# A change to a kernel

A Trainium2 kernel in Tile for eight cores. Each change is traced through the code before it is run; then its result is given, and at the end why.

## The reference

~~~python
import jax, jax.numpy as jnp
from jax import lax
import numpy as np
D_MODEL = 2048
BATCH = 1
SEQ = 256
DEPTH = 1
CHUNK = 64
Q_BLOCK = 128
CONV_WIDTH = D_MODEL // 2
CONV_GROUPS = 8
CONV_K = 3
V_DIM = 128
N_HEADS = (D_MODEL - CONV_WIDTH) // V_DIM
QK_NOPE = 128
QK_ROPE = 64
Q_RANK = 768
KV_RANK = 512
ATTN_WIDTH = N_HEADS * V_DIM
MIX_WIDTH = CONV_WIDTH + ATTN_WIDTH
IN_WIDTH = 3 * CONV_WIDTH + Q_RANK + KV_RANK + QK_ROPE
D_FF = 4 * D_MODEL
ROPE_THETA = 10000.0
EPS = 1e-6
NEG_INF = -1e30
kernel_name = "hybrid_conv_mla_sandwich_block"
def rms_norm(x, g):
    x32 = x.astype(jnp.float32)
    y = x32 * lax.rsqrt(jnp.mean(x32 * x32, axis=-1, keepdims=True) + EPS)
    return (y * g.astype(jnp.float32)).astype(x.dtype)
def group_rms_norm(x, g, n_groups):
    b, s, w = x.shape
    y = rms_norm(x.reshape(b, s, n_groups, w // n_groups), g.reshape(n_groups, w // n_groups))
    return y.reshape(b, s, w)
def apply_rope(x, cos, sin):
    x32 = x.astype(jnp.float32)
    x1, x2 = jnp.split(x32, 2, axis=-1)
    return jnp.concatenate([x1 * cos - x2 * sin, x2 * cos + x1 * sin], axis=-1).astype(x.dtype)
def short_conv_causal(u, w):
    rhs = w[:, None, :].astype(u.dtype)
    return lax.conv_general_dilated(
        u, rhs, window_strides=(1,), padding=[(CONV_K - 1, 0)],
        dimension_numbers=("NWC", "WIO", "NWC"), feature_group_count=u.shape[-1])
def chunk_causal_mla(q_nope, q_rope, k_nope, k_rope, v):
    s_len = q_nope.shape[1]
    scale = (QK_NOPE + QK_ROPE) ** -0.5
    chunk_id = jnp.arange(s_len) // CHUNK
    outs = []
    for start in range(0, s_len, Q_BLOCK):
        end = start + Q_BLOCK
        s = (jnp.einsum("bqhd,bkhd->bhqk", q_nope[:, start:end], k_nope[:, :end],
                        preferred_element_type=jnp.float32)
             + jnp.einsum("bqhr,bkr->bhqk", q_rope[:, start:end], k_rope[:, :end],
                          preferred_element_type=jnp.float32)) * scale
        visible = chunk_id[None, :end] <= chunk_id[start:end, None]
        s = jnp.where(visible, s, NEG_INF)
        p = jax.nn.softmax(s, axis=-1).astype(v.dtype)
        outs.append(jnp.einsum("bhqk,bkhd->bqhd", p, v[:, :end]))
    return jnp.concatenate(outs, axis=1)
def hybrid_mixer(h, w_in, conv_w, q_norm_g, w_uq, kv_norm_g, w_ukv, conv_out_g, attn_out_g, w_o):
    b, s, _ = h.shape
    proj = h @ w_in
    cuts = np.cumsum([CONV_WIDTH, CONV_WIDTH, CONV_WIDTH, Q_RANK, KV_RANK]).tolist()
    u, gate_b, gate_c, c_q, c_kv, k_rope_raw = jnp.split(proj, cuts, axis=-1)
    y_conv = gate_b * short_conv_causal(gate_c * u, conv_w)
    y_conv = group_rms_norm(y_conv, conv_out_g, CONV_GROUPS)
    q = (rms_norm(c_q, q_norm_g) @ w_uq).reshape(b, s, N_HEADS, QK_NOPE + QK_ROPE)
    q_nope, q_rope = q[..., :QK_NOPE], q[..., QK_NOPE:]
    kv = (rms_norm(c_kv, kv_norm_g) @ w_ukv).reshape(b, s, N_HEADS, QK_NOPE + V_DIM)
    k_nope, v = kv[..., :QK_NOPE], kv[..., QK_NOPE:]
    pos = jnp.arange(s, dtype=jnp.float32)
    inv_freq = jnp.power(ROPE_THETA, -jnp.arange(0, QK_ROPE, 2, dtype=jnp.float32) / QK_ROPE)
    ang = pos[:, None] * inv_freq[None, :]
    cos, sin = jnp.cos(ang), jnp.sin(ang)
    q_rope = apply_rope(q_rope, cos[None, :, None, :], sin[None, :, None, :])
    k_rope = apply_rope(k_rope_raw, cos[None], sin[None])
    o = chunk_causal_mla(q_nope, q_rope, k_nope, k_rope, v)
    y_attn = group_rms_norm(o.reshape(b, s, ATTN_WIDTH), attn_out_g, N_HEADS)
    return jnp.concatenate([y_conv, y_attn], axis=-1) @ w_o
def setup_float32(seed: int = 0) -> dict:
    key = jax.random.key(0)
    ks = jax.random.split(key, 17)
    def w(k, shape, fan_in):
        return jax.random.normal(k, shape, jnp.float32) * (fan_in ** -0.5)
    def gain(k, n):
        return 1.0 + 0.05 * jax.random.normal(k, (DEPTH, n), jnp.float32)
    return {
        "x": jax.random.normal(ks[0], (BATCH, SEQ, D_MODEL), jnp.float32),
        "pre_mix_g": gain(ks[1], D_MODEL),
        "w_in": w(ks[2], (DEPTH, D_MODEL, IN_WIDTH), D_MODEL),
        "conv_w": w(ks[3], (DEPTH, CONV_K, CONV_WIDTH), CONV_K),
        "q_norm_g": gain(ks[4], Q_RANK),
        "w_uq": w(ks[5], (DEPTH, Q_RANK, N_HEADS * (QK_NOPE + QK_ROPE)), Q_RANK),
        "kv_norm_g": gain(ks[6], KV_RANK),
        "w_ukv": w(ks[7], (DEPTH, KV_RANK, N_HEADS * (QK_NOPE + V_DIM)), KV_RANK),
        "conv_out_g": gain(ks[8], CONV_WIDTH),
        "attn_out_g": gain(ks[9], ATTN_WIDTH),
        "w_o": w(ks[10], (DEPTH, MIX_WIDTH, D_MODEL), MIX_WIDTH),
        "post_mix_g": gain(ks[11], D_MODEL),
        "pre_mlp_g": gain(ks[12], D_MODEL),
        "w_up": w(ks[13], (DEPTH, D_MODEL, D_FF), D_MODEL),
        "w_down": w(ks[14], (DEPTH, D_FF, D_MODEL), D_FF),
        "post_mlp_g": gain(ks[15], D_MODEL),
    }
def reference_float32(x, pre_mix_g, w_in, conv_w, q_norm_g, w_uq, kv_norm_g, w_ukv, conv_out_g,
              attn_out_g, w_o, post_mix_g, pre_mlp_g, w_up, w_down, post_mlp_g):
    for l in range(DEPTH):
        h = rms_norm(x, pre_mix_g[l])
        y = hybrid_mixer(h, w_in[l], conv_w[l], q_norm_g[l], w_uq[l], kv_norm_g[l], w_ukv[l],
                         conv_out_g[l], attn_out_g[l], w_o[l])
        x = x + rms_norm(y, post_mix_g[l])
        h = rms_norm(x, pre_mlp_g[l])
        m = jnp.square(jax.nn.relu(h @ w_up[l])) @ w_down[l]
        x = x + rms_norm(m, post_mlp_g[l])
    return x
_drawn_inputs = setup_float32
def setup_float32(seed=0):
    import zlib
    import numpy as np
    out = dict(_drawn_inputs(seed))
    spreads = {}
    factors = {}
    for name, (base, spread) in spreads.items():
        noise = np.random.default_rng([zlib.crc32(name.encode()), seed]).standard_normal(out[name].shape)
        drawn = base * np.exp(spread * noise) if base else spread * noise
        out[name] = __import__('jax').numpy.asarray(drawn.astype(out[name].dtype))
    for name, factor in factors.items():
        out[name] = (out[name] * factor).astype(out[name].dtype)
    return out
def setup_inputs():
    return {k: jnp.asarray(v).astype(jnp.bfloat16) for k, v in setup_float32(0).items()}
def reference(**inputs):
    out = reference_float32(**{k: v.astype(jnp.float32) for k, v in inputs.items()})
    return jax.tree.map(lambda v: v.astype(jnp.bfloat16), out)
~~~

## The kernel

This version passes the check below.

~~~python
import contextlib
import math
import numpy as np
import ml_dtypes
import concourse.bass as bass
from concourse import mybir
BF = mybir.dt.bfloat16
F32 = mybir.dt.float32
ACTF = mybir.ActivationFunctionType
ALU = mybir.AluOpType
AX = mybir.AxisListType
ET = mybir.EngineType
ALL = ("core_a", "core_b", "hbm")
EPS = 1e-6
def input_shard_spec():
    return {
        "conv_w": (None, None, ALL),
        "w_ukv": (None, None, ALL),
        "conv_out_g": (None, ALL),
        "attn_out_g": (None, ALL),
        "w_o": (None, None, ALL),
        "post_mix_g": (None, ALL),
        "w_up": (None, None, ALL),
        "w_down": (None, ALL, None),
    }
def _consts():
    lay = {}
    parts = {0: [], 1: []}
    pos = [0, 0]
    def put(g, name, arr):
        r, c = arr.shape
        a = np.zeros((128, c), np.float32)
        a[:r] = arr
        parts[g].append(a)
        lay[name] = (g, pos[g], pos[g] + c, r)
        pos[g] += c
    p = np.arange(256, dtype=np.float32)
    inv = np.power(np.float32(10000.0), -np.arange(0, 64, 2, dtype=np.float32) / np.float32(64.0)).astype(np.float32)
    ang = p[None, :] * inv[:, None]
    cos, sin = np.cos(ang), np.sin(ang)
    cos64 = np.concatenate([cos, cos], 0)
    sin64 = np.concatenate([-sin, sin], 0)
    put(0, "cosd", np.concatenate([cos64, cos64], 0))
    put(0, "sind", np.concatenate([sin64, sin64], 0))
    sw = np.zeros((128, 135), np.float32)
    for r in range(8):
        for t in range(16):
            sw[16 * r + t, 7 + 8 * t] = 1
    q = np.arange(128)
    put(1, "selw", sw)
    put(1, "sel2", (q[:, None] // 8 == q[None, :] // 8).astype(np.float32))
    put(1, "e16", (q[:, None] // 8 == np.arange(16)[None, :]).astype(np.float32))
    f = np.zeros((16, 256), np.float32)
    f[0:16:2, 0:128] = 1.0
    f[1:16:2, 128:256] = 1.0
    sc = np.zeros((8, 84, 2), np.float32)
    cbs = [np.concatenate(parts[g], 1).astype(ml_dtypes.bfloat16) for g in range(2)]
    mk = np.zeros((8, 84, 4), np.float32)
    for c in range(8):
        for j in range(2):
            for q in range(84):
                g = 168 * c + 84 * j + q
                mk[c, q, 2 * j + 0] = g < 768
                mk[c, q, 2 * j + 1] = 768 <= g < 1280
                sc[c, q, j] = 768 ** -0.5 if g < 768 else 512 ** -0.5
    return cbs, lay, f.astype(ml_dtypes.bfloat16), sc, mk.astype(ml_dtypes.bfloat16)
def kernel(tc, ins, outs):
    nc = tc.nc
    cb_np, lay, f_np, sc_np, mk_np = _consts()
    d_id = nc.inline_tensor(np.eye(128, dtype=np.float32).astype(ml_dtypes.bfloat16), name="c_ident")
    d_cb = [nc.inline_tensor(cb_np[g], name=f"c_bf{g}") for g in range(2)]
    d_sqk = nc.inline_tensor(f_np, name="c_sqk")
    d_sc = nc.inline_tensor(sc_np, name="c_sc")
    d_mk = nc.inline_tensor(mk_np, name="c_mk")
    out = outs[0]
    x = ins["x"]
    G8 = [list(range(8))]
    def sync_dep(a, b):
        tc.add_manual_dep(a.ins, b.ins.name, mybir.DependencyInfo(mybir.DependencyClass.Sync, mybir.DependencyReason.DATA), reason="pace")
    with contextlib.ExitStack() as stack:
        sb = stack.enter_context(tc.sbuf_pool(name="sb", bufs=1))
        pp = stack.enter_context(tc.psum_pool(name="ps", bufs=1))
        early = contextlib.ExitStack()
        cur = [early.enter_context(tc.sbuf_pool(name="early", bufs=1))]
        def M(name, shape, dt=BF):
            return sb.tile(shape, dt, name=name)
        def S(name, shape, dt=BF, tag=None):
            return cur[0].tile(shape, dt, name=name, tag=tag or name)
        def P(b, shape, dt=F32):
            return pp.tile(shape, dt, name=f"bk{b}", tag=f"bk{b}")
        cg = [M(f"cg{h}", [84, 8, 2, 128]) for h in range(2)]
        sg = [M(f"sg{h}", [16, 256]) for h in range(2)]
        cvg = [M(f"cvg{h}", [128, 8, 128]) for h in range(2)]
        atg = [M(f"atg{h}", [128, 8, 128]) for h in range(2)]
        yga = [M(f"yga{h}", [128, 8, 128]) for h in range(2)]
        yg = [M(f"yg{h}", [128, 8, 128]) for h in range(2)]
        ysg = [M(f"ysg{h}", [8, 128], F32) for h in range(2)]
        yo = M("yo", [128, 8, 64])
        mr_ = [[M(f"mr{h}{j}", [128, 512]) for j in range(4)] for h in range(2)]
        og = M("og", [128, 2, 8, 256])
        recvs = [*cg, *sg, *cvg, *atg, *yga, *yg, *ysg, yo, *mr_[0], *mr_[1], og]
        stack.enter_context(tc.manual_schedule(engines={ET.PE, ET.DVE, ET.Activation, ET.Pool, ET.SP}))
        ones = M("ones", [128, 128])
        nc.gpsimd.memset(ones[:], 1.0)
        cc = stack.enter_context(tc.collective(replica_groups=G8, shared_outs=[t[:] for t in recvs], sems=19))
        sems = list(cc.sems)
        ident = M("ident", [128, 128])
        grow1 = S("grow1", [16, 128])
        nc.scalar.dma_start(out=ident[:], in_=d_id[:, :])
        xs = [S(f"x{h}", [128, 2048]) for h in range(2)]
        def ld_x(h, q, eng=nc.sync):
            eng.dma_start(out=xs[h][:, q * 1024:(q + 1) * 1024], in_=x[0, h * 128:(h + 1) * 128, q * 1024:(q + 1) * 1024])
        ld_x(0, 1)
        nc.sync.dma_start(out=grow1[:], in_=ins["pre_mix_g"][0, :].rearrange("(k p) -> k p", p=128))
        ld_x(0, 0, nc.scalar)
        ld_x(1, 1, nc.scalar)
        nc.scalar.preload_act_table_set("natural_log_exp_and_others")
        pid = nc.sync.partition_id()
        pidv = nc.vector.partition_id()
        chain = []
        def ld(o, i, depth=4):
            d = nc.sync.dma_start(out=o, in_=i)
            if len(chain) >= depth:
                sync_dep(d, chain[-depth])
            chain.append(d)
            return d
        wc = S("wc", [128, 16, 256])
        for q in (3, 0, 1, 2):
            if q == 1:
                ld_x(1, 0)
            nc.sync.dma_start(out=wc[:, q * 4:(q + 1) * 4, :], in_=ins["w_in"][0, q * 512:(q + 1) * 512, bass.ds(pid * 168 + 2984, 256)].rearrange("(k p) f -> p k f", p=128))
        mk = S("mk", [84, 4])
        nc.sync.dma_start(out=mk[:], in_=d_mk[bass.ds(pid, 1), :, :].rearrange("o p f -> (o p) f"))
        sqs = S("sqs", [84, 2], F32)
        nc.sync.dma_start(out=sqs[:], in_=d_sc[bass.ds(pid, 1), :, :].rearrange("o p f -> (o p) f"))
        wq = S("wq", [84, 10, 256])
        wkv = S("wkv", [84, 7, 256])
        wv = S("wv", [128, 16, 3, 128])
        def ld_wv(j, q):
            return ld(wv[:, q * 4:(q + 1) * 4, j, :], ins["w_in"][0, q * 512:(q + 1) * 512, bass.ds(pid * 128 + 1024 * j, 128)].rearrange("(k p) f -> p k f", p=128))
        wv_ld = {}
        wv_ld[2, 0] = ld_wv(2, 0)
        wv_ld[2, 1] = ld_wv(2, 1)
        ld(wkv[:, 1:6, :], ins["w_ukv"][0, 72:492, :].rearrange("(k p) f -> p k f", p=84))
        cb = [M(f"cb{g}", [128, cb_np[g].shape[1]]) for g in range(2)]
        ld(cb[0][:], d_cb[0][:, :])
        sqk = M("sqk", [16, 256])
        nc.sync.dma_start(out=sqk[:], in_=d_sqk[:, :])
        nc.gpsimd.memset(wq[:, 9, :], 0.0)
        nc.sync.dma_start(out=wq[0:12, 9, 0:192], in_=ins["w_uq"][0, 756:768, bass.ds(pid * 192, 192)])
        wq_ld = ld(wq[:, 0:9, :], ins["w_uq"][:, :, :].flatten()[bass.ds(pid * 192, 756 * 1536)].rearrange("(k p f) -> p k f", p=84, f=1536)[:, :, 0:256])
        for j in (2, 0, 1):
            for q in range(4):
                if (j, q) not in wv_ld:
                    wv_ld[j, q] = ld_wv(j, q)
        wo = M("wo", [128, 16, 256])
        for q in (2, 3, 0, 1):
            wo_ld = ld(wo[:, q * 4:(q + 1) * 4, :], ins["w_o"][0, q * 512:(q + 1) * 512, :].rearrange("(k p) f -> p k f", p=128))
        wup_ld = []
        wup = M("wup", [128, 16, 1024])
        kord = [*range(0, 16, 2), *range(1, 16, 2)]
        for n, q in enumerate(kord):
            wup_ld.append(ld(wup[:, q:(q + 1), :], ins["w_up"][0, q * 128:(q + 1) * 128, :].rearrange("(k p) f -> p k f", p=128)))
            if n == 15:
                ld(cb[1][:], d_cb[1][:, :])
                xo = M("xo", [128, 2, 256])
                for h in range(2):
                    nc.sync.dma_start(out=xo[:, h, :], in_=x[0, bass.ds(pid * 16 + 128 * h, 16), :].rearrange("t (j f) -> (t j) f", j=8))
                gpost = M("gpost", [128, 256])
                nc.sync.dma_start(out=gpost[:], in_=ins["post_mlp_g"][0, :].rearrange("(j f) -> j f", j=8).unsqueeze(0).broadcast_to([16, 8, 256]))
        wdn = M("wdn", [128, 8, 2048])
        eps = M("eps", [128, 1], F32)
        nc.gpsimd.memset(eps[:], EPS)
        eps2 = M("eps2", [128, 1], F32)
        nc.gpsimd.memset(eps2[:], EPS * EPS)
        lsc = M("lsc", [128, 1], F32)
        nc.gpsimd.memset(lsc[:], 0.5 * math.log(1.0 / 192.0))
        grow2 = S("grow2", [24, 128])
        nc.gpsimd.memset(grow2[:], 0.0)
        grq = S("grq", [1, 1344])
        nc.gpsimd.memset(grq[:, 1280:1344], 1.0)
        nc.gpsimd.dma_start(out=grq[:, 0:768], in_=ins["q_norm_g"][:, :])
        nc.gpsimd.dma_start(out=grq[:, 768:1280], in_=ins["kv_norm_g"][:, :])
        nc.gpsimd.dma_start(out=grow2[0:16, :], in_=ins["pre_mlp_g"][0, :].rearrange("(k p) -> k p", p=128))
        nc.gpsimd.dma_start(out=grow2[16:18, :], in_=ins["post_mix_g"][0, :].rearrange("(k p) -> k p", p=128))
        nc.gpsimd.dma_start(out=grow2[18:19, :], in_=ins["conv_out_g"][:, :])
        nc.gpsimd.dma_start(out=grow2[19:20, :], in_=ins["attn_out_g"][:, :])
        nc.gpsimd.dma_start(out=grow2[20:23, :], in_=ins["conv_w"][0, :, :])
        identf = M("identf", [128, 128], F32)
        nc.gpsimd.tensor_copy(identf[:], ident[:])
        nc.gpsimd.memset(wkv[:, 0, :], 0.0)
        nc.gpsimd.memset(wkv[:, 6, :], 0.0)
        nc.gpsimd.dma_start(out=wkv[12:84, 0, :], in_=ins["w_ukv"][0, 0:72, :])
        nc.gpsimd.dma_start(out=wkv[0:20, 6, :], in_=ins["w_ukv"][0, 492:512, :])
        onesf = M("onesf", [8, 128], F32)
        nc.gpsimd.memset(onesf[:], 1.0)
        dsw = S("dsw", [84, 256])
        nc.gpsimd.tensor_copy(dsw[:, 0:128].rearrange("p (h j) -> p h j", h=2), ident[0:84, 20:84].unsqueeze(1).broadcast_to([84, 2, 64]))
        dv = dsw[:, 128:256].rearrange("p (h j) -> p h j", h=2)
        for j in range(2):
            nc.gpsimd.tensor_copy(dv[:, :, 32 * j:32 * j + 32], ident[0:84, 52 - 32 * j:84 - 32 * j].unsqueeze(1).broadcast_to([84, 2, 32]))
        mlr = M("mlr", [1, 384])
        nc.gpsimd.memset(mlr[:], 0.0)
        nc.gpsimd.memset(mlr[:, 0:64], 1.0)
        nc.gpsimd.memset(mlr[:, 320:384], -1e30)
        def C(name):
            g, a, b, r = lay[name]
            return cb[g][:r, a:b]
        cnt = [0]
        def rsqrt(o, i, scale, n=128, bias=None, p0=0, mid=None):
            cnt[0] += 1
            t = S(f"lnt{cnt[0]}", [128, o.shape[-1]], F32, tag="lnt%d_%d" % (o.shape[-1], cnt[0] % 2))
            nc.scalar.activation(t[p0:p0 + n, :], i, ACTF.Ln, bias=eps[p0:p0 + n, :], scale=scale)
            if mid is not None:
                mid()
            if bias is None:
                nc.scalar.activation(o, t[p0:p0 + n, :], ACTF.Exp, scale=-0.5)
            else:
                nc.scalar.activation(o, t[p0:p0 + n, :], ACTF.Exp, scale=-0.5, bias=bias)
        groups = {}
        def bc(dst, src, pat, kind="repeat", group=None, last=True):
            g = groups.get(group) or [sems.pop(0), 0, []]
            if group:
                groups[group] = g
            g[1] += cc.remote_dma_broadcast_einops(dst, src, remote_sem=g[0], **{kind: pat})
            g[2].append(dst)
            if last:
                cc.wait_inc(g[0], g[1], acquire=g[2])
        def warm(b, n, w=128):
            pw = P(b, [128, 128])
            for _ in range(n):
                nc.tensor.matmul(pw[:, 0:w], ones[:], ones[:, 0:w], start=True, stop=True)
        warm(6, 24)
        gps = P(7, [128, 16], BF)
        nc.tensor.transpose(gps[:], grow1[:], ident[0:16, 0:16])
        gA = M("gA", [128, 16], F32)
        nc.vector.tensor_copy(gA[:], gps[:])
        ssx = [S(f"ssx{h}", [128, 1], F32) for h in range(2)]
        ssxa = [S(f"ssxa{h}", [128, 1], F32) for h in range(2)]
        hT = S("hT", [128, 16, 256])
        xg2 = M("xg2", [128, 16, 256])
        junk = [wdn[:, h, :] for h in range(2)]
        tb = [P(b, [128, 4, 256], BF) for b in range(4)]
        gq1 = S("gq1", [1, 168])
        gc = S("gc", [84, 2], F32)
        gB = M("gB", [128, 24], F32)
        def hsl(h):
            return slice(h * 128, (h + 1) * 128)
        def tr(h, b):
            hs = hsl(h)
            for k in range(4):
                kt = 4 * b + k
                nc.tensor.transpose(tb[b][:, k, hs], xs[h][:, kt * 128:(kt + 1) * 128], ident[:])
            if b == 2 or (b == 1 and h == 1):
                for k in range(4):
                    kt = 4 * b + k
                    nc.scalar.activation(hT[:, kt, hs], tb[b][:, k, hs], ACTF.Copy, scale=gA[:, kt:kt + 1])
            else:
                nc.vector.tensor_tensor(hT[:, 4 * b:4 * b + 4, hs], tb[b][:, :, hs], gA[:, 4 * b:4 * b + 4].unsqueeze(2).broadcast_to([128, 4, 128]), ALU.mult)
        def sqx(h, fs, acc):
            nc.scalar.activation(junk[h][:, fs], xs[h][:, fs], ACTF.Square, accum_out=acc[:])
        pc = [P(4 + h, [84, 2, 128]) for h in range(2)]
        def c_mm(h, q):
            for k in range(4 * q, 4 * q + 4):
                for j in range(2):
                    nc.tensor.matmul(pc[h][:, j, :], wc[:, k, 88 + 84 * j:172 + 84 * j], hT[:, k, hsl(h)], start=(k == 12 and j == 0), stop=(k == 11), skip_group_check=True)
        for b in (2, 3, 0, 1):
            tr(0, b)
        sqx(0, slice(1024, 2048), ssxa[0])
        c_mm(0, 3)
        tr(1, 2)
        tr(1, 3)
        warm(6, 5)
        c_mm(0, 0)
        nc.vector.tensor_copy(gq1[:], grq[:, bass.ds(pidv * 168, 168)])
        tr(1, 0)
        tr(1, 1)
        sqx(0, slice(0, 1024), ssx[0])
        nc.gpsimd.tensor_add(ssx[0][:], ssx[0][:], ssxa[0][:])
        c_mm(1, 3)
        nc.vector.scalar_tensor_tensor(junk[1][:, 1024:2048], xs[1][:, 1024:2048], 1.0, xs[1][:, 1024:2048], ALU.mult, ALU.mult, accum_out=ssxa[1][:])
        gps2 = P(7, [128, 2], F32)
        for j in range(2):
            nc.tensor.matmul(gps2[0:84, j:j + 1], gq1[0:1, 84 * j:84 * j + 84], ones[0:1, 0:1], start=True, stop=True)
        nc.vector.tensor_copy(gc[:], gps2[0:84, 0:2])
        c_mm(0, 1)
        Rp = [None, None]
        R = [S(f"R{h}", [128, 128], F32) for h in range(2)]
        def r_chain(h):
            Rp[h] = P(3 if h == 0 else 7, [128, 128])
            nc.tensor.matmul(Rp[h][:], ssx[h][:].broadcast_to([128, 128]), identf[:], start=True, stop=True)
        er = [S(f"er{h}", [1, 128]) for h in range(2)]
        def r_evac(h):
            rsqrt(R[h][:], Rp[h][:], 1.0 / 2048)
        def er_evac(h):
            nc.vector.tensor_scalar(er[h][:], Rp[h][0:1, :], EPS / 2048, None, ALU.mult)
        c_mm(0, 2)
        gps3 = P(6, [128, 24], BF)
        nc.tensor.transpose(gps3[:], grow2[:], ident[0:24, 0:24])
        c_mm(1, 0)
        c_mm(1, 1)
        c_mm(1, 2)
        def xg2_evac(b, k0=0, k1=4):
            nc.vector.tensor_tensor(xg2[:, 4 * b + k0:4 * b + k1, :], tb[b][:, k0:k1, :], gB[:, 4 * b + k0:4 * b + k1].unsqueeze(2).broadcast_to([128, k1 - k0, 256]), ALU.mult)
        cs = [S(f"cs{h}", [84, 2, 128]) for h in range(2)]
        csq = [S(f"csq{h}", [84, 2, 128]) for h in range(2)]
        ssl = [S(f"ssl{h}", [2, 2, 128]) for h in range(2)]
        pss = [None, None]
        for h in range(2):
            for j in range(2):
                if h == 0:
                    g = nc.vector.tensor_scalar(cs[h][:, j, :], pc[h][:, j, :], gc[:, j:j + 1], None, ALU.mult)
                else:
                    g = nc.scalar.activation(cs[h][:, j, :], pc[h][:, j, :], ACTF.Copy, scale=gc[:, j:j + 1])
            if h == 0:
                sync_dep(wq_ld, g)
            bc(cg[h][:].rearrange("p r j f -> p r (j f)"), cs[h][:].rearrange("p j f -> p (j f)"), "R p f -> S p R f", group="c1" if h else None, last=not h)
            for j in range(2):
                nc.scalar.activation(csq[h][:, j, :], pc[h][:, j, :], ACTF.Square, scale=sqs[:, j:j + 1])
        def ss_mk(h):
            pss[h] = P(7, [2, 128])
            for j in range(2):
                nc.tensor.matmul(pss[h][:], mk[:, 2 * j:2 * j + 2], csq[h][:, j, :], start=(j == 0), stop=(j == 1))
        def ss_send(h):
            nc.vector.tensor_copy(ssl[h][:, 0, :], pss[h][:])
            g = nc.vector.tensor_sub(ssl[h][:, 1, :], pss[h][:], ssl[h][:, 0, :])
            bc(sg[h][:], ssl[h][:].rearrange("p a f -> p (a f)"), "R p f -> S (R p) f", group=None if h else "c1")
            return g
        nc.vector.tensor_copy(gB[:], gps3[:])
        xg2_evac(3)
        ss_mk(0)
        sync_dep(wv_ld[2, 2], ss_send(0))
        r_chain(0)
        er_evac(0)
        r_evac(0)
        sqx(1, slice(0, 1024), ssx[1])
        xg2_evac(0)
        def conv_mm(j, q, half=None):
            fs = slice(0, 256) if half is None else hsl(half)
            o = pu[j][:] if half is None else pu[j][:, fs] if j == 2 else pu[j, half][:]
            for k in range(4 * q, 4 * q + 4):
                nc.tensor.matmul(o, wv[:, k, j, :], hT[:, k, fs], start=(k == 0), stop=(k == 15), skip_group_check=True)
        pu = {2: P(6, [128, 256])}
        conv_mm(2, 0)
        conv_mm(2, 1)
        cosR = [S(f"cosR{h}", [128, 128], F32) for h in range(2)]
        sinR = [S(f"sinR{h}", [128, 128], F32) for h in range(2)]
        def rope_tab(h):
            nc.gpsimd.tensor_mul(cosR[h][:], R[h][:], C("cosd")[:, hsl(h)])
            nc.gpsimd.tensor_mul(sinR[h][:], R[h][:], C("sind")[:, hsl(h)])
        rope_tab(0)
        nc.gpsimd.tensor_copy(wq[:, :, 192:224], wq[:, :, 160:192])
        nc.gpsimd.tensor_copy(wq[:, :, 224:256], wq[:, :, 128:160])
        csT = S("csT", [128, 256])
        nc.gpsimd.tensor_copy(csT[0:64, :], C("cosd")[0:64, :])
        nc.gpsimd.tensor_copy(csT[64:128, :], C("sind")[64:128, :])
        dg = S("dg", [128, 3, 128])
        for i in range(3):
            nc.gpsimd.tensor_scalar(dg[:, i, :], ident[:], gB[:, 20 + i:21 + i], None, ALU.mult)
        R2 = S("R2", [128, 256], F32)
        gg2 = M("gg2", [128, 2], F32)
        def W(name, shape, dt=BF):
            return [S(f"{name}{h}", shape, dt) for h in range(2)]
        X1, X2, X3 = [None] * 2, [None] * 2, [None] * 2
        lnq = [S(f"lnq{h}", [128, 256], F32, tag=f"x{h}") for h in range(2)]
        Rkq, rv, lnv = W("Rkq", [128, 2, 128], F32), W("rv", [128, 1], F32), W("lnv", [128, 1], F32)
        kr1, kr2, qrc = W("kr1", [128, 128], F32), W("kr2", [128, 128], F32), W("qrc", [128, 128], F32)
        krT, kT, qT, qrT, vt = W("krT", [128, 128]), W("kT", [128, 128]), W("qT", [128, 128]), W("qrT", [128, 128]), W("vt", [128, 128])
        cgt = [cg[h][:].rearrange("p r j f -> p (r j) f") for h in range(2)]
        def kv_mm(h):
            X1[h] = P(4 if h == 0 else 0, [128, 4, 128])
            c = cgt[h]
            nc.tensor.matmul(X1[h][:, 0, :], dsw[:, 0:128], c[:, 15, :], start=True, stop=True)
            nc.tensor.matmul(X1[h][:, 1, :], dsw[:, 128:256], c[:, 15, :], start=True, stop=True)
            for t in range(7):
                nc.tensor.matmul(X1[h][:, 2, :], wkv[:, t, 0:128], c[:, 9 + t, :], start=(t == 0), stop=(t == 6))
            for t in range(7):
                nc.tensor.matmul(X1[h][:, 3, :], c[:, 9 + t, :], wkv[:, t, 128:256], start=(t == 0), stop=(t == 6))
        def q_mm(h, m):
            if X3[h] is None:
                X3[h] = P(5 if h == 0 else 7, [128, 2, 128])
            for t in range(10):
                nc.tensor.matmul(X3[h][:, m, :], wq[:, t, m * 128:(m + 1) * 128], cgt[h][:, t, :], start=(t == 0), stop=(t == 9))
        def ss_mm(h):
            X2[h] = P(3, [128, 257])
            for i in range(2):
                for a in range(2):
                    nc.tensor.matmul(X2[h][:, i * 128:(i + 1) * 128], sqk[:, i * 128:(i + 1) * 128], sg[h][:, a * 128:(a + 1) * 128], start=(a == 0), stop=False)
                nc.tensor.matmul(X2[h][:, i * 128:(i + 1) * 128], ones[0:1, :], er[h][:], start=False, stop=True)
            for a in range(2):
                nc.tensor.matmul(X2[h][:, 256:257], sg[h][:, a * 128:(a + 1) * 128], sqk[:, 128:129], start=(a == 0), stop=False)
            nc.tensor.matmul(X2[h][:, 256:257], er[h][:], ones[0:1, 0:1], start=False, stop=True)
            nc.scalar.activation(lnq[h][:], X2[h][:, 0:256], ACTF.Ln, bias=eps2[:])
            nc.scalar.activation(Rkq[h][:, 1, :], lnq[h][:, 128:256], ACTF.Exp, scale=-0.5)
            nc.scalar.activation(Rkq[h][:, 0, :], lnq[h][:, 0:128], ACTF.Exp, scale=-0.5, bias=lsc[:])
            nc.scalar.activation(lnv[h][:], X2[h][:, 256:257], ACTF.Ln, bias=eps2[:])
            nc.scalar.activation(rv[h][:], lnv[h][:], ACTF.Exp, scale=-0.5)
        def v_evac(h):
            nc.scalar.activation(vt[h][:], X1[h][:, 3, :], ACTF.Copy, scale=rv[h][:])
        def kr_evac(h):
            nc.vector.tensor_mul(kr1[h][:], X1[h][:, 0, :], cosR[h][:])
            nc.vector.tensor_mul(kr2[h][:], X1[h][:, 1, :], sinR[h][:])
            nc.vector.tensor_add(krT[h][:], kr1[h][:], kr2[h][:])
        def k_evac(h):
            nc.vector.tensor_mul(kT[h][:], X1[h][:, 2, :], Rkq[h][:, 1, :])
        def q_evac(h):
            nc.vector.tensor_mul(qrc[h][:], X3[h][:, 1, :], csT[:, hsl(h)])
            nc.vector.tensor_mul(qrT[h][:], qrc[h][:], Rkq[h][:, 0, :])
            nc.vector.tensor_mul(qT[h][:], X3[h][:, 0, :], Rkq[h][:, 0, :])
        psc, pe, rs, ri, pn, ppt, pT, po, osq, ats, ro = ([None, None] for _ in range(11))
        def score(a):
            nk = 128 * (a + 1)
            psc[a] = P(5 if a == 0 else 7, [128, nk])
            for kb in range(a + 1):
                o = psc[a][:, kb * 128:(kb + 1) * 128]
                nc.tensor.matmul(o, qrT[a][:], krT[kb][:], start=True, stop=False)
                nc.tensor.matmul(o, qT[a][:], kT[kb][:], start=False, stop=(kb != a))
                if kb == a:
                    nc.tensor.matmul(o, mlr[:, 0:128], mlr[:, 256:384], start=False, stop=True)
            nmx = S(f"nmx{a}", [128, 1], F32)
            nc.vector.reduce_max(nmx[:], psc[a][:], AX.X, negate=True)
            pe[a] = S(f"pe{a}", [128, nk])
            rs[a] = S(f"rs{a}", [128, 1], F32)
            nc.scalar.activation(pe[a][:], psc[a][:], ACTF.Exp, bias=nmx[:], accum_out=rs[a][:])
            if a == 0:
                score_n(a)
        def score_n(a):
            nk = 128 * (a + 1)
            ri[a] = S(f"ri{a}", [128, 1], F32)
            nc.vector.reciprocal(ri[a][:], rs[a][:])
            pn[a] = S(f"pn{a}", [128, nk])
            nc.vector.tensor_scalar(pn[a][:], pe[a][:], ri[a][:], None, ALU.mult)
        def ptrans(a):
            nk = 128 * (a + 1)
            ppt[a] = P(4 if a == 0 else 0, [128, nk], BF)
            for kt in range(a + 1):
                nc.tensor.transpose(ppt[a][:, kt * 128:(kt + 1) * 128], pn[a][:, kt * 128:(kt + 1) * 128], ident[:])
            pT[a] = S(f"pT{a}", [128, nk])
            nc.vector.tensor_copy(pT[a][:], ppt[a][:])
        def pvmm(a):
            po[a] = P(5 if a == 0 else 7, [128, 128])
            for kt in range(a + 1):
                nc.tensor.matmul(po[a][:], vt[kt][:], pT[a][:, kt * 128:(kt + 1) * 128], start=(kt == 0), stop=(kt == a))
            osq[a] = S(f"osq{a}", [128, 128])
            nc.scalar.activation(osq[a][:], po[a][:], ACTF.Square)
        def onorm(a):
            pos_ = P(4 if a == 0 else 0, [128, 128])
            nc.tensor.matmul(pos_[:], ones[:], osq[a][:], start=True, stop=True)
            ro[a] = S(f"ro{a}", [128, 128], F32)
            rsqrt(ro[a][:], pos_[:], 1.0 / 128)
        def send_at(a):
            ats[a] = S(f"ats{a}", [128, 128])
            g = nc.vector.scalar_tensor_tensor(ats[a][:], po[a][:], gB[:, 19:20], ro[a][:], ALU.mult, ALU.mult)
            sync_dep(wup_ld[4] if a else wo_ld, g)
            bc(atg[a][:], ats[a][:], "R p f -> S p R f", group="at1" if a else None)
        yc = [S(f"yc{h}", [128, 128], F32, tag=f"kr1{h}") for h in range(2)]
        ycs = [S(f"ycs{h}", [128, 128]) for h in range(2)]
        rc = [S(f"rc{h}", [128, 128], F32, tag=f"kr2{h}") for h in range(2)]
        cvs = [S(f"cvs{h}", [128, 128]) for h in range(2)]
        ce = [S(f"ce{h}", [128, 128], F32) for h in range(2)]
        cu = [S(f"cu{h}", [128, 130]) for h in range(2)]
        bR = [S(f"bR{h}", [128, 128], F32) for h in range(2)]
        nc.gpsimd.memset(cu[0][:, 0:2], 0.0)
        def c_evac(h):
            nc.vector.tensor_mul(ce[h][:], pu[2][:, hsl(h)], R2[:, hsl(h)])
        def conv_in(h):
            if h:
                nc.vector.tensor_copy(cu[1][:, 0:2], cu[0][:, 128:130])
            nc.vector.tensor_mul(cu[h][:, 2:130], pu[0, h][:], ce[h][:])
        def conv_taps(h):
            pt = P((3, 6)[h], [128, 128])
            for i in range(3):
                nc.tensor.matmul(pt[:], dg[:, i, :], cu[h][:, i:i + 128], start=(i == 0), stop=(i == 2))
            nc.vector.tensor_mul(bR[h][:], pt[:], R[h][:])
        def ymul(h):
            nc.vector.tensor_mul(yc[h][:], pu[1, h][:], bR[h][:])
            nc.scalar.activation(ycs[h][:], yc[h][:], ACTF.Square)
        def cnorm_a(h):
            pcs = P(2, [128, 128])
            nc.tensor.matmul(pcs[:], ones[:], ycs[h][:], start=True, stop=True)
            rsqrt(rc[h][:], pcs[:], 1.0 / 128)
        def cnorm_b(h):
            g = nc.vector.scalar_tensor_tensor(cvs[h][:], yc[h][:], gB[:, 18:19], rc[h][:], ALU.mult, ALU.mult)
            sync_dep(wup_ld[(0, 6)[h]], g)
            bc(cvg[h][:], cvs[h][:], "R p f -> S p R f")
        py = [[P(5, [128, 128]), P(4, [128, 128])], None]
        def wo_mm(h, k0, k1, fts=(0, 1)):
            for ft in fts:
                for k in range(k0, k1):
                    rhs = cvg[h][:, k, :] if k < 8 else atg[h][:, k - 8, :]
                    nc.tensor.matmul(py[h][ft][:], wo[:, k, ft * 128:(ft + 1) * 128], rhs, start=(k == 8), stop=(k == 7))
        ysa = [S(f"ysa{h}", [128, 128]) for h in range(2)]
        ys = [S(f"ys{h}", [128, 128]) for h in range(2)]
        ysq = [S(f"ysq{h}", [128, 2, 128]) for h in range(2)]
        yos = M("yos", [128, 8, 2, 2, 16])
        def y_evac(h, mid=None):
            g = nc.vector.tensor_scalar(ysa[h][:], py[h][0][:], gg2[:, 0:1], None, ALU.mult)
            bc(yga[h][:], ysa[h][:], "R p f -> S p R f", group=f"y{h}", last=False)
            for ft in range(2):
                nc.scalar.activation(ysq[h][:, ft, :], py[h][ft][:], ACTF.Square)
            if mid is not None:
                mid()
            yos_evac(h)
        def y_send(h):
            pys = P(2, [1, 128])
            for ft in range(2):
                nc.tensor.matmul(pys[:], ones[:, 0:1], ysq[h][:, ft, :], start=(ft == 0), stop=(ft == 1))
            yss = S(f"yss{h}", [1, 128], F32, tag=f"csq{h}")
            g = nc.vector.tensor_copy(yss[:], pys[:])
            sync_dep(wup_ld[(3, 9)[h]], g)
            bc(ysg[h][:], yss[:], "R p f -> S (R p) f", group=f"y{h}")
        def y_send2(h):
            nc.vector.tensor_scalar(ys[h][:], py[h][1][:], gg2[:, 1:2], None, ALU.mult)
            bc(yg[h][:], ys[h][:], "R p f -> S p R f", group="yo" if h else "at1", last=h)
        def yos_evac(h):
            for ft in range(2):
                nc.scalar.activation(yos[:, :, h, ft, :], py[h][ft][:].rearrange("p (s t) -> p s t", s=8), ACTF.Copy, scale=gB[:, 16 + ft:17 + ft])
        htmp = S("htmp", [128, 2, 16, 128], tag="wc")
        hts = [htmp[:, h, :, :] for h in range(2)]
        Rys = [M(f"Ry{h}", [128, 128]) for h in range(2)]
        xg2v = xg2[:].rearrange("p (r a) f -> p r a f", a=2)
        def h2(h, a, r0, r1):
            t = hts[h][:, 8 * a + r0:8 * a + r1, :]
            src = (yga, yg)[a][h][:, r0:r1, :]
            nc.vector.tensor_tensor(t, src, Rys[h][:].unsqueeze(1).broadcast_to([128, r1 - r0, 128]), ALU.mult)
            xv = xg2v[:, r0:r1, a, h * 128:(h + 1) * 128]
            nc.vector.tensor_tensor(xv, t, xv, ALU.add)
        def h2_st(h, mid=None):
            pry = P(2, [128, 128])
            nc.tensor.matmul(pry[:], onesf[:], ysg[h][:], start=True, stop=True)
            rsqrt(Rys[h][:], pry[:], 1.0 / 2048, mid=mid)
        def conv(j, q0, q1, h):
            for q in range(q0, q1):
                conv_mm(j, q, h)
        kv_mm(0)
        ss_mk(1)
        ss_mm(0)
        xg2_evac(1, 0, 4)
        ss_send(1)
        nc.vector.tensor_add(ssx[1][:], ssx[1][:], ssxa[1][:])
        kr_evac(0)
        q_mm(0, 0)
        q_mm(0, 1)
        k_evac(0)
        q_evac(0)
        r_chain(1)
        er_evac(1)
        r_evac(1)
        nc.gpsimd.tensor_mul(R2[:, hsl(0)], R[0][:], R[0][:])
        rope_tab(1)
        nc.gpsimd.tensor_mul(R2[:, hsl(1)], R[1][:], R[1][:])
        xg2_evac(2, 0, 2)
        conv(2, 2, 4, 0)
        score(0)
        v_evac(0)
        c_evac(0)
        ss_mm(1)
        xg2_evac(2, 2, 4)
        pu[0, 0] = P(1, [128, 128])
        conv(0, 0, 2, 0)
        kv_mm(1)
        ptrans(0)
        conv(0, 2, 4, 0)
        pvmm(0)
        conv_in(0)
        kr_evac(1)
        pu[1, 0] = P(2, [128, 128])
        conv(1, 0, 1, 0)
        onorm(0)
        conv_taps(0)
        conv(1, 1, 3, 0)
        conv(1, 3, 4, 0)
        conv(2, 2, 3, 1)
        for j in range(4):
            for q in range(4):
                ld(wdn[:, q * 2:(q + 1) * 2, j * 512:(j + 1) * 512], ins["w_down"][0, q * 256:(q + 1) * 256, j * 512:(j + 1) * 512].rearrange("(k p) f -> p k f", p=128))
        send_at(0)
        ymul(0)
        q_mm(1, 1)
        cnorm_a(0)
        q_mm(1, 0)
        conv(2, 3, 4, 1)
        k_evac(1)
        cnorm_b(0)
        q_evac(1)
        v_evac(1)
        nc.vector.tensor_copy(gg2[:], gB[:, bass.ds(pidv * 2, 2)])
        nc.vector.tensor_mul(gg2[:], gg2[:], gB[:, 16:18])
        c_evac(1)
        pu[0, 1] = P(1, [128, 128])
        conv(0, 0, 1, 1)
        wo_mm(0, 8, 16)
        score(1)
        wo_mm(0, 0, 8)
        conv(0, 1, 3, 1)
        y_evac(0, mid=lambda: score_n(1))
        y_send(0)
        conv(0, 3, 4, 1)
        ptrans(1)
        conv_in(1)
        y_send2(0)
        pu[1, 1] = P(3, [128, 128])
        conv(1, 0, 2, 1)
        pvmm(1)
        conv_taps(1)
        h2_st(0)
        conv(1, 2, 3, 1)
        onorm(1)
        h2(0, 0, 0, 2)
        send_at(1)
        conv(1, 3, 4, 1)
        ymul(1)
        py[1] = [P(1, [128, 128]), P(6, [128, 128])]
        warm(0, 7)
        pb = [[P(((4, 0), (7, 6))[h][g], [128, 4, 128]) for g in range(2)] for h in range(2)]
        def up_mm(h, k0, k1):
            for n in range(k0, k1):
                k = kord[n]
                for m in range(8):
                    nc.tensor.matmul(pb[h][m // 4][:, m % 4, :], wup[:, k, m * 128:(m + 1) * 128], xg2[:, k, h * 128:(h + 1) * 128], start=(n == 0 and m % 4 == 0), stop=(n == 15), skip_group_check=True)
        def act_fn(h):
            a = S(f"act{h}", [128, 8, 128])
            rl = S(f"rl{h}", [128, 8, 128])
            for g in range(2):
                gs = slice(4 * g, 4 * g + 4)
                nc.scalar.activation(rl[:, gs, :], pb[h][g][:], ACTF.Relu)
                nc.vector.tensor_mul(a[:, gs, :], rl[:, gs, :], rl[:, gs, :])
            return a
        up_mm(0, 0, 2)
        cnorm_a(1)
        h2(0, 0, 2, 4)
        cnorm_b(1)
        h2(0, 0, 4, 8)
        up_mm(0, 2, 3)
        wo_mm(1, 8, 16)
        up_mm(0, 3, 5)
        wo_mm(1, 0, 8)
        y_evac(1)
        up_mm(0, 5, 6)
        y_send(1)
        bc(yo[:], yos[:].rearrange("p s h a t -> p s (h a t)"), "R p S f -> S p R f", kind="rearrange", group="yo", last=False)
        h2(0, 1, 0, 3)
        h2(0, 1, 3, 8)
        y_send2(1)
        up_mm(0, 6, 7)
        h2_st(1)
        h2(1, 0, 0, 2)
        h2(1, 0, 2, 5)
        h2(1, 0, 5, 8)
        h2(1, 1, 0, 3)
        h2(1, 1, 3, 8)
        up_mm(0, 7, 10)
        for k in range(10, 16):
            up_mm(1, k - 10, k - 9)
            up_mm(0, k, k + 1)
        up_mm(1, 6, 8)
        early.close()
        cur[0] = stack.enter_context(tc.sbuf_pool(name="late", bufs=1, reuse_waits="tile"))
        ryo = S("ryo", [128, 2], F32)
        for h in range(2):
            rj = S(f"rj{h}", [128, 16])
            nc.vector.scalar_tensor_tensor(rj[:], Rys[h][:, bass.ds(pidv * 16, 16)], 1.0, C("e16"), ALU.mult, ALU.mult, accum_out=ryo[:, h:h + 1])
        yv = yo[:].rearrange("p j (h a t) -> p j h a t", h=2, a=2)
        sel2 = S("sel2", [128, 128], F32)
        nc.gpsimd.tensor_copy(sel2[:], C("sel2"))
        yp = S("yp", [128, 2, 2, 16, 8])
        for h in range(2):
            for b in range(2):
                nc.gpsimd.tensor_copy(yp[:, h, b, :, :], yv[:, :, h, b, :].rearrange("p j t -> p t j"))
        pz = P(3, [128, 2, 2, 128])
        for h in range(2):
            for b in range(2):
                nc.tensor.matmul(pz[:, h, b, :], yp[:, h, b, :, :].rearrange("p t j -> p (t j)"), ident[:], start=True, stop=True)
        acts = [act_fn(0), None]
        z = S("z", [128, 2, 256], F32)
        zj = S("zj", [128, 2, 256])
        zs = S("zs", [128, 2], F32)
        for h in range(2):
            nc.vector.scalar_tensor_tensor(z[:, h, :], pz[:, h, :, :].rearrange("p b f -> p (b f)"), ryo[:, h:h + 1], xo[:, h, :], ALU.mult, ALU.add)
            nc.scalar.activation(zj[:, h, :], z[:, h, :], ACTF.Square, accum_out=zs[:, h:h + 1])
        up_mm(1, 8, 12)
        pzs = P(3, [128, 2])
        nc.tensor.matmul(pzs[:], sel2[:], zs[:], start=True, stop=True)
        rz1 = S("rz1", [128, 2], F32)
        nc.vector.tensor_scalar(rz1[:], pzs[:], 1.0 / 2048, EPS, ALU.mult, ALU.add)
        rz2 = S("rz2", [128, 2], F32)
        nc.vector.reciprocal(rz2[:], rz1[:])
        lz2 = S("lz2", [128, 2], F32)
        nc.scalar.activation(lz2[:], rz2[:], ACTF.Ln)
        rz4 = S("rz4", [128, 2], F32)
        nc.vector.tensor_mul(rz4[:], rz2[:], rz2[:])
        nc.vector.tensor_scalar(rz4[:], rz4[:], 1.0 / 2048, None, ALU.mult)
        up_mm(1, 12, 16)
        acts[1] = act_fn(1)
        selw0 = lay["selw"][1]
        def down(h, j, cols=(0, 512), bank=None, mid=None):
            c0, c1_ = cols
            pd = P((1, 5, 2, 3)[j % 4 if bank is None else bank], [128, c1_ - c0])
            for m in range(8):
                if m == 3 and mid is not None:
                    mid()
                nc.tensor.matmul(pd[:], acts[h][:, m, :], wdn[:, m, j * 512 + c0:j * 512 + c1_], start=(m == 0), stop=(m == 7))
            ms = S(f"ms{h}{j}{c0}", [128, c1_ - c0])
            if j % 2:
                g = nc.scalar.copy(ms[:], pd[:])
                if c0:
                    sync_dep(stores[0], g)
            else:
                nc.vector.tensor_copy(ms[:], pd[:])
            bc(mr_[h][j][:, c0:c1_], ms[:], "R (S t) f -> S (R t) f", kind="rearrange", group=f"m{h}" if j < 4 - h else None, last=j >= 3 - h)
        pm = [P(4, [128, 256]), P(0, [128, 256])]
        def fsum(h, j8):
            o = selw0 + 7 - j8
            nc.tensor.matmul(pm[h][:], cb[1][:, o:o + 128], mr_[h][j8 // 2][:, (j8 % 2) * 256:(j8 % 2) * 256 + 256], start=(j8 == 0), stop=(j8 == 7))
        fin = {}
        stores = []
        def final_a(h):
            mj = S(f"mj{h}", [128, 256])
            mss = S(f"mss{h}", [128, 1], F32)
            nc.scalar.activation(mj[:], pm[h][:], ACTF.Square, accum_out=mss[:])
            pmg = S(f"pmg{h}", [128, 256], F32)
            nc.vector.tensor_mul(pmg[:], pm[h][:], gpost[:])
            fin[h] = (mss, pmg)
        def final_b(h):
            mss, pmg = fin[h]
            pms = P(7 - h, [128, 1])
            nc.tensor.matmul(pms[:], sel2[:], mss[:], start=True, stop=True)
            lm = S(f"lm{h}", [128, 1], F32)
            nc.scalar.activation(lm[:], pms[:], ACTF.Ln, bias=eps[:], scale=rz4[:, h:h + 1])
            rf = S(f"rf{h}", [128, 1], F32)
            nc.scalar.activation(rf[:], lm[:], ACTF.Exp, scale=-0.5, bias=lz2[:, h:h + 1])
            oo = S(f"oo{h}", [128, 256])
            nc.vector.scalar_tensor_tensor(oo[:], pmg[:], rf[:], z[:, h, :], ALU.mult, ALU.add)
            ov = out[0, h * 128:(h + 1) * 128, :].rearrange("(r t) (j f) -> (t j) r f", t=16, j=8)
            w = 32 if h else 128
            for i, p0 in enumerate(range(0, 128, w)):
                p1 = p0 + w
                bc(og[p0:p1, h, :, :], oo[p0:p1, :], "R p f -> S p R f")
                d = (nc.sync, nc.scalar)[i % 2].dma_start(out=ov[p0:p1], in_=og[p0:p1, h, :, :])
                stores.append(d)
        for j in range(4):
            down(0, j)
        down(1, 0)
        for j8 in range(8):
            fsum(0, j8)
        final_a(0)
        down(1, 1, mid=lambda: final_b(0))
        down(1, 2)
        down(1, 3, (0, 256), bank=3)
        down(1, 3, (256, 512), bank=0)
        for j8 in range(8):
            fsum(1, j8)
        final_a(1)
        final_b(1)
~~~

## The check

Each version is built for the chip and then run in the instruction-level simulator with its race detector on. The run must end, and the outputs must be finite and agree with the reference within bounds. A version can fail by a data race, a semaphore race, a deadlock, NaN or inf, wrong values, a read of memory that it has not written, or a refusal by the build. The simulator fills memory that was never written with NaN and refuses most reads of bytes that still belong to an earlier tile. Tile gives a tile its slot at its first write; tiles of one tag take their slots in the order in which the code first writes them, while other ready work may be reordered; a deadlock over slots is found when the kernel is built.

## Change 1, to the kernel above

~~~diff
--- before.py
+++ after.py
@@ -631,6 +631,8 @@
         h2(0, 0, 2, 4)
         cnorm_b(1)
         h2(0, 0, 4, 8)
+        h2(0, 1, 0, 3)
+        h2(0, 1, 3, 8)
         up_mm(0, 2, 3)
         wo_mm(1, 8, 16)
         up_mm(0, 3, 5)
@@ -639,19 +641,17 @@
         up_mm(0, 5, 6)
         y_send(1)
         bc(yo[:], yos[:].rearrange("p s h a t -> p s (h a t)"), "R p S f -> S p R f", kind="rearrange", group="yo", last=False)
-        h2(0, 1, 0, 3)
-        h2(0, 1, 3, 8)
         y_send2(1)
-        up_mm(0, 6, 7)
+        up_mm(0, 6, 9)
         h2_st(1)
         h2(1, 0, 0, 2)
         h2(1, 0, 2, 5)
         h2(1, 0, 5, 8)
         h2(1, 1, 0, 3)
         h2(1, 1, 3, 8)
-        up_mm(0, 7, 10)
-        for k in range(10, 16):
-            up_mm(1, k - 10, k - 9)
+        up_mm(0, 9, 11)
+        for k in range(11, 16):
+            up_mm(1, k - 11, k - 10)
             up_mm(0, k, k + 1)
         up_mm(1, 6, 8)
         early.close()
~~~

### Trace

1. The hunks, in order.
   - Hunk 1 adds `h2(0, 1, 0, 3)` and `h2(0, 1, 3, 8)` before `up_mm(0, 2, 3)`. They touch `yg[0]`, `Rys[0]`, `htmp` half 0 and the odd k tiles of `xg2`, columns 0:128.
   - Hunk 2a removes the same two calls from after the `yo` broadcast.
   - Hunk 2b turns `up_mm(0, 6, 7)` into `up_mm(0, 6, 9)`: banks 4 and 0, `wup`, `xg2`.
   - Hunk 2c turns `up_mm(0, 7, 10)` into `up_mm(0, 9, 11)`. The loop becomes `for k in range(11, 16)` with `up_mm(1, k - 11, k - 10)`: banks 7 and 6 as well. `up_mm(1, 6, 8)` after the loop stays.

2. Hunk 1: has `yg[0]` arrived, and is its wait set up, before the new read? `y_send2(0)` broadcasts it with `group="yo" if h else "at1"` and `last=h`, which is 0, so no wait is issued there. The wait comes from `send_at(1)`, whose `bc(..., group="at1" if a else None)` has `last=True`; `cc.wait_inc(g[0], g[1], acquire=g[2])` then covers both `yg[0]` and `atg[1]`, with the total count. `send_at(1)` stands before `up_mm(0, 0, 2)`, ahead of the moved calls. The acquire precedes the read.

3. Can that earlier wait make a cycle across cores? DVE now holds at `h2(0, 1, 0, 3)` until all cores have sent at1. Each core's part needs `ys[0]` and `ats[1]`, both produced by DVE instructions earlier in its own stream. `cnorm_b(1)` is also before the moved calls. The following DVE work, `ysa[1]` in `y_evac(1)` and the `yss` copy, is not needed for any at1 send. No cycle.

4. Could weight pacing close one? `sync_dep(wup_ld[(3, 9)[h]], g)` makes load 9 wait for `yss` of half 1. That copy needs PE work up to `up_mm(0, 5, 6)`, hence loads 0 to 5. Load 4 waits on `send_at(1)` and load 6 on `cnorm_b(1)`, both ahead of the moved calls. `up_mm(0, 6, 9)` needs loads 6, 7 and 8, and sits after `y_send(1)` on PE. Load 9 is first needed by `up_mm(0, 9, 11)`, later still. This closes.

5. Operands of the moved calls: `Rys[0]` is written by `h2_st(0)`, before `onorm(1)`. `h2` writes `hts[0][:, 8:16, :]`, while the a = 0 calls use rows 0:8, so no scratch overlap. `xv` is `xg2v[:, r, 1, 0:128]`, k = 2r+1. Earlier `up_mm(0, 0, 2)` reads `kord[0]`, `kord[1]` = 0, 2, even tiles. No reader sees an odd tile before its update.

6. Hunk 2b: `up_mm(0, 6, 9)` takes n = 6, 7, 8, that is k = 12, 14, 1. Tile 1 is the first odd one; it is now written by `h2(0, 1, 0, 3)` far earlier. Tile's tracking orders PE behind that DVE write. Fine.

7. Hunk 2c for half 0: the calls cover n = 0–1, 2, 3–4, 5, 6–8, 9–10, then k = 11, 12, 13, 14, 15 from the loop. That is 0 to 15 once each, with `start` at n = 0 and `stop` at n = 15. Half 0 is complete.

8. Half 1: is every n covered? First trip k = 11: `up_mm(1, 0, 1)`, n = 0. Middle trip k = 13: `up_mm(1, 2, 3)`, n = 2. Last trip k = 15: `up_mm(1, 4, 5)`, n = 4. Then `up_mm(1, 6, 8)` does n = 6, 7; later `up_mm(1, 8, 12)` and `up_mm(1, 12, 16)` do 8 to 15. n = 5 is never issued. Formerly k = 15 gave `up_mm(1, 5, 6)`; the loop lost one trip and the following call was not widened.

9. What n = 5 carries: `kord[5]` = 10, features 1280 to 1407 of the 2048-wide contraction. For tokens 128 to 255, `pb[1]` sums 15 of 16 tiles. The banks are still started by n = 0 and all columns written, so nothing is unwritten, NaN or unbalanced: `stop` at n = 15 still comes. About a quarter of the rms of `h @ w_up` is missing; relu-square, `w_down` and the final norm carry it into the output, and renormalising cannot restore the lost direction.

10. Banks: `pb[1]` takes 7 and 6 at n = 0, after `y_send2(1)` has read `py[1][1]` in bank 6; that order is unchanged. `pry` in bank 2 for `h2_st(1)` still follows `pys`. No conflict is added.

11. Weighing: the moved reads are acquired and ordered, no cycle appears, and bank use holds. The skipped n = 5 for half 1 is certain on every schedule and raises no error. The run should end with finite outputs whose second 128 tokens differ from the reference by far more than rounding.

Verdict before the run: it gives wrong values (chance of passing: 3 in 100).

### Result

The version gave wrong values.

~~~text
AssertionError: relative error 1.170929e-01 > 2e-2
assert 0.11709294480015024 < 0.02
~~~

## Trying a fix

Step 8 found this fault: the loop ends at `up_mm(1, 4, 5)` and `up_mm(1, 6, 8)` resumes, so n = 5 of half 1 is never issued. The relative error 1.170929e-01 against the bound 2e-2 is that missing tile, `kord[5]` = 10. The call after the loop has to start at 5.

~~~diff
--- before.py
+++ after.py
@@ -654,5 +654,5 @@
             up_mm(1, k - 11, k - 10)
             up_mm(0, k, k + 1)
-        up_mm(1, 6, 8)
+        up_mm(1, 5, 8)
         early.close()
         cur[0] = stack.enter_context(tc.sbuf_pool(name="late", bufs=1, reuse_waits="tile"))
~~~

Half 1 then takes n = 0 to 4 in the loop, 5 to 7 after it and 8 to 15 later, each once, with one `start` per bank and one `stop` per region. Tile 10 of `xg2` and its `wup` load are already used by half 0. No tile, bank or semaphore is added. The moved `h2` calls ran to completion in the failing version, so a hidden second fault is unlikely. Chance of passing: 96 in 100.

The patched version passed the check.

The run confirms that issuing n = 5 for half 1 brings the output within bounds; the patched version was not run on a chip. The patch cures the fault: the loop gives n = 0 to 4, `up_mm(1, 5, 8)` gives 5 to 7, and nothing is issued twice. It gives up no part of the change and adds no order. None of the hunks is proven alone.

## Why change 1 failed

The rule comes from the code: every accumulator has to be given each k tile of its contraction once, and nothing in the build counts them. Before the change, the six trips of `range(10, 16)` gave half 1 its n = 0 to 5, so `up_mm(1, 6, 8)` met them exactly. A chip would be harmed as well (not run): matmuls add into PSUM only what is issued, so the missing product is missing there too.

The trace in hindsight. Step 8 decided it, by listing the loop's trips and the call after them; step 9 correctly drew finite wrong numbers from that. The conclusion of step 3, no cycle, is borne out, since both runs ended with the moved `h2` calls in place.

To carry over. When a change shifts the bounds of an interleaved loop that issues parts of a contraction, list every index per accumulator, including the fixed-bound calls after the loop, and check that each appears exactly once.
